# A change to a kernel

A Trainium2 kernel in raw Bass. Each change is traced through the code before it is run; then its result is given, and at the end why.

## The inputs

From the reference program:

~~~python
D_MODEL = 1024
BATCH = 1
SEQ = 1024
DEPTH = 1
DEC_BATCH = 8
DEC_SEQ = 4
PAST_LEN = 1024
PAGE_SIZE = 128
HEAD_DIM = 64
MIX_W = D_MODEL
N_HEADS = MIX_W // HEAD_DIM
H_FOX = N_HEADS // 2
H_NSA = N_HEADS - H_FOX
NSA_KV = 2
NSA_GH = H_NSA // NSA_KV
FOX_W = H_FOX * HEAD_DIM
NSA_W = H_NSA * HEAD_DIM
KV_W = NSA_KV * HEAD_DIM
CMP_LEN = 32
CMP_STRIDE = 16
CMP_HID = 4 * HEAD_DIM
SEL_LEN = 64
N_SELECT = 16
WINDOW = 512
Q_BLOCK = 128
N_BUCKETS = 32
MAX_DISTANCE = 128
D_FF = ((8 * D_MODEL // 3 + 127) // 128) * 128
CONV_W = 3
FORGET_BIAS = 4.0
IN_COLS = 3 * FOX_W + H_FOX + NSA_W + 6 * KV_W + 3 * H_NSA
EPS = 1e-6
NEG = -1e30
TINY = 1e-30
FORCE_SCORE = 1e4
SCALE = HEAD_DIM ** -0.5
kernel_name = 'hymba_fox_nsa_convffn_step'
_drawn_inputs = setup_inputs
def setup_inputs(seed: int = 0) -> dict:
    key = jax.random.key(seed)
    ks = jax.random.split(key, 24)
    n_pages = PAST_LEN // PAGE_SIZE
    n_used = DEC_BATCH * n_pages
    n_pool = n_used + max(1, n_used // 4)
    w_buf = min(WINDOW, PAST_LEN)
    def nrm(k, shape, s=1.0):
        return s * jax.random.normal(k, shape, jnp.float32)
    page_table = jax.random.permutation(ks[0], n_pool)[:n_used].reshape(DEC_BATCH, n_pages).astype(jnp.int32)
    return {
        'x_prompt': nrm(ks[1], (BATCH, SEQ, D_MODEL)),
        'x_sample': nrm(ks[2], (DEC_BATCH, DEC_SEQ, D_MODEL)),
        'cache_fox_kv': nrm(ks[3], (DEPTH, n_pool, PAGE_SIZE, 2, H_FOX, HEAD_DIM)),
        'cache_fox_logf': jax.nn.log_sigmoid(FORGET_BIAS + nrm(ks[4], (DEPTH, n_pool, PAGE_SIZE, H_FOX))),
        'cache_nsa_kv': nrm(ks[5], (DEPTH, n_pool, PAGE_SIZE, 4, NSA_KV, HEAD_DIM)),
        'state_win_kv': nrm(ks[6], (DEPTH, DEC_BATCH, w_buf, 2, NSA_KV, HEAD_DIM)),
        'state_conv': nrm(ks[7], (DEPTH, DEC_BATCH, CONV_W - 1, D_FF)),
        'page_table': page_table,
        'norm1_g': 1.0 + nrm(ks[8], (DEPTH, D_MODEL), 0.05),
        'w_in': nrm(ks[9], (DEPTH, D_MODEL, IN_COLS), D_MODEL ** -0.5),
        'b_forget': FORGET_BIAS + nrm(ks[10], (DEPTH, H_FOX), 0.1),
        'cmp_pos': nrm(ks[11], (DEPTH, 2, CMP_LEN, HEAD_DIM), 0.1),
        'cmp_w1': nrm(ks[12], (DEPTH, 2, CMP_LEN * HEAD_DIM, CMP_HID), (CMP_LEN * HEAD_DIM) ** -0.5),
        'cmp_b1': nrm(ks[13], (DEPTH, 2, CMP_HID), 0.01),
        'cmp_w2': nrm(ks[14], (DEPTH, 2, CMP_HID, HEAD_DIM), CMP_HID ** -0.5),
        'out_norm_g': 1.0 + nrm(ks[15], (DEPTH, MIX_W), 0.05),
        'w_out': nrm(ks[16], (DEPTH, MIX_W, D_MODEL), MIX_W ** -0.5),
        'norm2_g': 1.0 + nrm(ks[17], (DEPTH, D_MODEL), 0.05),
        'w_gu': nrm(ks[18], (DEPTH, D_MODEL, 2 * D_FF), D_MODEL ** -0.5),
        'conv_w': nrm(ks[19], (DEPTH, CONV_W, D_FF), CONV_W ** -0.5),
        'conv_b': nrm(ks[20], (DEPTH, D_FF), 0.01),
        'w_down': nrm(ks[21], (DEPTH, D_FF, D_MODEL), D_FF ** -0.5),
        'rel_bias': nrm(ks[22], (N_BUCKETS, H_NSA), 0.3),
        'final_norm_g': 1.0 + nrm(ks[23], (D_MODEL,), 0.05),
    }
def setup_inputs(seed=0):
    import zlib
    import numpy as np
    out = dict(_drawn_inputs(seed))
    spreads = {}
    factors = {'cmp_b1': 6.128, 'conv_b': 8.0}
    for name, (base, spread) in spreads.items():
        noise = np.random.default_rng([zlib.crc32(name.encode()), seed]).standard_normal(out[name].shape)
        drawn = base * np.exp(spread * noise) if base else spread * noise
        out[name] = jnp.asarray(drawn.astype(out[name].dtype))
    for name, factor in factors.items():
        out[name] = (out[name] * factor).astype(out[name].dtype)
    return out
~~~

## The kernel

This version passes the check below. Parts that the changes do not touch are left out, as marked.

~~~python
import math
from contextlib import ExitStack
import numpy as np
import concourse.bass as bass
from concourse import mybir
F32 = mybir.dt.float32
BF16 = mybir.dt.bfloat16
FR = mybir.dt.float32r
I32 = mybir.dt.int32
ALU = mybir.AluOpType
ACT = mybir.ActivationFunctionType
AX = mybir.AxisListType.X
ds = bass.ds
P = 128
D = 1024
T = 1024
NB, NQ = 8, 4
NS = NB * NQ
# ... lines 19 to 21 left out
HD = 64
H = 8
G = 2
GH = H // G
# ... lines 26 to 28 left out
NC = T // NSTR - 1
NSEL = T // HD + 1
WIN = 512
NBK = 32
FF = 2816
NF = FF // P
EPS = 1e-6
NEG = -1e30
C_QF, C_KF, C_VF, C_F, C_QN, C_NSA, C_WIN, C_GATE, C_END = 0, 512, 1024, 1536, 1544, 2056, 2568, 2824, 2848
# ... lines 38 to 44 stand in the diff
    def __init__(self, eng, sem):
        self.eng, self.sem, self.done, self.at = eng, sem, 0, 0
    def enter(self, i, per):
        self.at, self.k, self.per = self.done + i * per, 0, per
# ... lines 49 to 51 left out
        self.at, self.k = self.done, 0
# ... lines 53 to 72 left out
    def sb(self, name, shape, dt=F32):
        return self.stack.enter_context(self.nc.sbuf_tensor(name, shape, dt))
# ... lines 75 to 78 left out
    def sem(self, name):
        self.sems.append(self.nc.alloc_semaphore(name))
        return self.sems[-1]
    def block(self):
        return self.stack.enter_context(self.nc.Block())
def split(ph, name, shape):
    return ph.sb(f"{name}_hi", shape, FR), ph.sb(f"{name}_lo", shape, FR)
# ... lines 86 to 91 left out
def front(c):
# ... lines 93 to 95 left out
    seqs = lambda b: first_seq[b + 1] - first_seq[b]
    turn_of = lambda q: next((b, 1, q - first_seq[b], 1) for b in range(NBAT) if first_seq[b] <= q < first_seq[b + 1])
    steps = [(b, k, a) for b in range(NBAT) for k in range(2) for a in range(2)]
    turns = [(b, k, s, half) for b in range(NBAT) for k in range(2) for s in range(seqs(b)) for half in range(2)]
    number = {t: n for n, t in enumerate(turns)}
    during = {m: [] for m in range(-1, len(steps))}
    for b in range(NBAT):
        for k in range(2):
            mine = [t for t in turns if t[0:2] == (b, k)]
            m = 4 * b + 2 * k - 2
            if m < 0:
                during[-1] += mine
            else:
                during[m] += mine[:SB]
                during[m + 1] += mine[SB:]
    last_of = lambda b, k: number[b, k, seqs(b) - 1, 1] + 1
    with Phase(nc) as ph:
        ro = ph.sb("ro_rows", [H, 383])
        oh = ph.sb("oh_prompt", [NBK + 1, 383])
        rel = ph.sb("rel_diff", [NBK, NBK + 1])
        one_last = ph.sb("one_last", [NBK + 1, 1])
# ... lines 117 to 133 stand in the diff
        hs = ph.sb("cmp_hidden", [P, 4, SB * G * 64])
        NPOOL = d["cache_fox_logf"].shape[1]
        lpool = ph.sb("logf_pool", [NPOOL, P, H])
# ... lines 137 to 140 left out
        tr = [ph.ps(f"cmp_tr{i}", [P, 512]) for i in range(2)]
        hid = [ph.ps(f"cmp_hid{i}", [P, 512]) for i in range(2)]
        out = ph.ps("cmp_out", [P, 2, 512])
# ... lines 144 to 149 stand in the diff
        s_id = ph.sem("fills")
        s_pe = ph.sem("table_products")
        s_v = ph.sem("table_copies")
# ... lines 153 to 156 left out
        s_small = ph.sem("cmp_small_loaded")
        s_lf = ph.sem("logf_pool_loaded")
        s_pid = ph.sem("page_ids_wide_loaded")
        s_pos = ph.sem("cmp_pos_loaded")
        s_tl = ph.sem("wide_tables_loaded")
# ... lines 162 to 165 left out
        s_wd = ph.sem("cmp_w1_split")
        s_px = ph.sem("pos_turned")
        s_pad = ph.sem("cmp_pads_zeroed")
        s_ph = ph.sem("pos_rounded")
        s_ps = ph.sem("pos_split")
# ... lines 171 to 180 stand in the diff
        s_kv = ph.sem("cmp_out_copied")
        s_lt = ph.sem("logf_pages_transposed")
        s_cum = ph.sem("sample_cum")
        block = ph.block()
        w1_d = d["cmp_w1"][0]
        def load_rows(eng, which, q, part):
# ... lines 187 to 191 left out
            for i in range(4):
                p = 4 * part + i
                side = slice((p % 2) * 64, (p % 2) * 64 + 64)
                src = d["cache_nsa_kv"][0, ds(pages[i], 1)].rearrange("a (n r) w g e -> (a n) r (w g) e", r=2)
                for r in range(2):
                    eng.dma_start(rows[q % SB][side, p // 2, :, r, :], src[:, r, 0:4, :]).then_inc(s_rows[part][q % SB], 16)
        def load_w1(eng, n):
            k, half = n // 2, n % 2
            if n >= 2:
                eng.wait_ge(s_wd, n - 1)
            eng.dma_start(raw[n % 2][:, :, :], w1_d[k].rearrange("(j p) n -> p j n", p=P)[:, 8 * half:8 * half + 8, :]).then_inc(s_raw[n % 2], 16)
        @block.sync
        def _(sp):
# ... lines 205 to 208 left out
            sp.wait_ge(s_pt, 48)
            for q in range(seqs(0)):
                load_rows(sp, mybir.EngineType.SP, q, 0)
# ... lines 212 to 229 stand in the diff
            sp.wait_ge(s_v, 6)
            sp.dma_start(d["rep_d"], ro[:, :].rearrange("h (a n) -> h a n", a=1).to_broadcast([H, P, 383])).then_inc(s_st, 16)
            sp.dma_start(c.misc[:, :], d["c_misc"]).then_inc(s_ms, 16)
            sp.dma_start(c.smisc[:, :], d["c_smisc"]).then_inc(s_ms, 16)
            sp.wait_ge(s_st, 16)
            for h in range(H):
# ... lines 236 to 242 stand in the diff
            sp.dma_start(c.wr[0][:, :, :], d["w_in"][0].rearrange("(k p) n -> p k n", p=P)[:, :, C_VF:C_VF + 512]).then_inc(c.s_wr[0], 16)
            sp.wait_ge(s_hid, FIRST_DONE)
# ... lines 245 to 250 left out
        def _(pool):
            pool.memset(c.ident[:, :], 0.0).then_inc(s_id, 1)
            pool.memset(rbx[:, :, :, :, :], 0.0).then_inc(s_id, 1)
            pool.wait_ge(s_id, 2)
            pool.affine_select(out=c.ident[:, :], in_=c.ident[:, :], compare_op=ALU.not_equal, fill=1.0, base=0,
                               pattern=[[-1, P]], channel_multiplier=1).then_inc(s_id, 1)
            pool.memset(c.one[:, :], 1.0).then_inc(s_id, 1)
# ... lines 258 to 279 left out
        def _(pe):
            def turn(t):
                b, k, s, half = t
                n = number[t]
                q = first_seq[b] + s
                if k == 0 and half == 0:
                    pe.wait_ge(s_rows[0][q % SB], 128 * (q // SB + 1))
                    pe.wait_ge(s_rows[1][q % SB], 128 * (q // SB + 1))
                if n >= 2:
                    pe.wait_ge(s_lo, n - 1)
                for g in range(G):
                    for a in range(2):
                        at = g * 256 + a * P
                        part = rows[q % SB][:, 2 * half + a, 2 * k + g, :, :].rearrange("p r e -> p (r e)")
                        ins = pe.transpose(tr[n % 2][:, at:at + P], part, c.ident[:, :])
# ... lines 295 to 304 stand in the diff
                    pe.wait_ge(s_g, m - 1)
                for j in range(16):
                    if b == 0 and a == 0 and j == 0:
# ... lines 308 to 316 stand in the diff
                    ins = pe.matmul(dst, wt[1], x[0], start=False, stop=(j == 15))
                    if j % 4 == 1 and between:
                        turn(between.pop(0))
# ... lines 320 to 347 stand in the diff
                if b == 1:
                    pe.wait_ge(s_cum, 1)
                for g in range(G):
                    for a in range(2):
                        rhs = hs[:, a, 0:S * G * 64].rearrange("p (s g n) -> p s g n", s=S, g=G)[:, :, g, :]
                        pe.matmul(out[g * HD:(g + 1) * HD, 0, 0:S * 64].rearrange("p (s n) -> p s n", s=S), w2[:, 0, a, :], rhs,
                                  start=(a == 0), stop=(a == 1))
                for s in range(S):
                    for g in range(G):
                        for a in range(2):
                            at = (s * G + g) * 64
                            ins = pe.matmul(out[0:64, 1, at:at + HD], hs[:, 2 + a, at:at + 64], w2[:, 1, a, :],
                                            start=(a == 0), stop=(a == 1))
                ins.then_inc(s_o, 1)
            def tables():
                pe.wait_ge(s_ld, 16 * 4)
# ... lines 364 to 377 stand in the diff
            def gathered():
                pe.wait_ge(s_lf, 16)
                pe.wait_ge(s_oh, 2)
                pe.wait_ge(s_v, 6)
                for h in range(H):
# ... lines 383 to 401 stand in the diff
                    pe.wait_ge(s_lc, 1)
                    pe.wait_ge(s_kv, 1)
                    for p in range(PAGES):
                        ins = pe.transpose(out[0:NB * H, p // 4, (p % 4) * P:(p % 4 + 1) * P], lf[:, p, :], c.ident[:, :])
# ... lines 406 to 412 left out
        def _(act):
            def round_w1(n):
                k, half = n // 2, n % 2
                act.wait_ge(s_raw[n % 2], 16 * (n // 2 + 1))
                act.activation(w1[0][:, k, 8 * half:8 * half + 8, :], raw[n % 2][:, :, :], ACT.Copy).then_inc(s_wh, 1)
            def round_rows(t):
                b, k, s, half = t
                n = number[t]
                if b:
                    act.wait_ge(s_hid, 4 * (b - 1) + 2 * k + 2)
                act.wait_ge(s_tr, n + 1)
                act.activation(kept(xt[k][0], s, half), turned(n), ACT.Copy).then_inc(s_hi, 1)
            def gelu(m):
# ... lines 426 to 451 stand in the diff
                    round_rows(t)
                gelu(m)
# ... lines 454 to 459 left out
        def _(dve):
            def rest_w1(n):
                k, half = n // 2, n % 2
                at = np.s_[:, k, 8 * half:8 * half + 8, :]
                dve.wait_ge(s_wh, n + 1)
                dve.tensor_tensor(w1[1][at], raw[n % 2][:, :, :], w1[0][at], ALU.subtract).then_inc(s_wd, 1)
            def rest_rows(t):
                b, k, s, half = t
# ... lines 468 to 473 stand in the diff
                dve.tensor_copy(c.kc[:, first_seq[b]:first_seq[b] + S, :], out[:, 0, 0:S * 64].rearrange("p (s n) -> p s n", s=S))
                dve.tensor_copy(c.vc[:, first_seq[b]:first_seq[b] + S, :], out[0:64, 1, 0:S * P].rearrange("p (s n) -> p s n", s=S)).then_inc(s_kv, 1)
            dve.wait_ge(s_id, 5)
            for k in range(2):
                for t in xt[k]:
                    for s in range(SB):
                        ins = dve.tensor_copy(t[:, s, :, :, 64:CP], c.zero[:, :].to_broadcast([P, G * 8 * (CP - 64)])
# ... lines 481 to 513 stand in the diff
            dve.tensor_scalar(pidf[:, :], pidf[:, :], pno[0:NPOOL, 0:1], None, ALU.is_equal).then_inc(s_oh, 1)
            for m in range(2, len(steps)):
# ... lines 516 to 521 stand in the diff
                    dve.wait_ge(s_lg, 1)
                    dve.tensor_copy(lf[:, :, :].rearrange("n p (b h) -> n p b h", b=NB),
                                    ps_row[:, :].rearrange("n (h b p) -> n p b h", h=H, b=NB)).then_inc(s_lc, 1)
                if m == 6:
                    dve.wait_ge(s_lt, 1)
                    dve.tensor_tensor_scan(c.cum[0:64, 0:T], c.one[0:64, :].to_broadcast([64, T]),
# ... lines 528 to 535 left out
def far_end(c):
    nc = c.nc
    at = nc.sbuf_top
    def place(name, shape, dt=F32):
        nonlocal at
        at -= 4 * math.prod(shape[1:])
        return nc.alloc_sbuf_tensor_at(name, shape, dt, offset=at)
    c.wr = [place(f"w_rows{i}", [P, KD, 512]) for i in range(2)]
    end = at
    c.ws1 = tuple(place(f"w_rows_split1_{n}", [P, KD, 512], FR) for n in ("hi", "lo"))
    at = end
# ... lines 547 to 577 left out
def project(c):
# ... lines 579 to 593 left out
    steps = [(ci, t) for ci in range(4) for t in range(NR)] + [(ci, x) for ci in (4, 5) for x in range(12)]
# ... lines 595 to 619 left out
    with Phase(nc) as ph:
        ph.far("w_rows_split1_place", [P, 2, KD, 512])
        c.at_kr = nc.sbuf_base
        ws = [split(ph, "w_rows_split0", [P, KD, 512]), c.ws1]
        c.kr = [nc.alloc_sbuf_tensor_at(f"fox_k_pages{i}", [P, QB, 2, 512], F32, offset=c.at_kr + i * 4 * QB * 2 * 512) for i in range(2)]
# ... lines 625 to 659 left out
        def split_store(eng, n, name, sems):
            j, a, m = third(ksteps[n])
            at = np.s_[j * P:(j + 1) * P, a * CH:a * CH + m]
# ... lines 663 to 666 left out
        def _(sp):
            sp.dma_start(w[1][:, :, :], w_in[:, :, C_KF:C_KF + 512]).then_inc(s_w[1], 16)
            for t in range(4, NR):
                sp.wait_ge(s_xn, t - 3)
                src = d["x_prompt"][0, t * P:(t + 1) * P, :] if t < NT else d["x_sample"].rearrange("b q n -> (b q) n")
                sp.dma_start(x[t % 4][0:ROWS[t], :], src).then_inc(c.s_x1[t % 4], 16)
# ... lines 673 to 705 left out
        def _(pe):
            def turn_x(t):
# ... lines 708 to 711 left out
                for k in range(KD):
                    ins = pe.transpose(ntp[t % 2][:, k, 0:rows], xn[t % 2][0:rows, k * P:(k + 1) * P], c.ident[0:rows, 0:rows])
                ins.then_inc(s_nt, 1)
            def transposes(n):
# ... lines 716 to 722 left out
                for j in range(nb):
                    ins = pe.transpose(tp[n % 2][:, j, 0:rows], z[s % 3][0:rows, c0 + j * P:c0 + (j + 1) * P],
                                       c.ident[0:rows, 0:rows])
                ins.then_inc(s_tr, 1)
            def product(s):
# ... lines 728 to 732 left out
                for k in range(KD):
                    if t == 0 and k % KP == 0:
                        pe.wait_ge(s_lo, PIECES * ci + k // KP + 1)
                    if rowwise[s]:
                        rows = ROWS[t]
                        ins = split_products(pe, acc[s % 2][0:rows, 0:width(ci)], c.hT, ws[ci % 2], np.s_[:, k, t * P:t * P + rows],
# ... lines 739 to 760 left out
        def _(act):
            def copy(t):
                act.wait_ge(s_nt, t + 1)
                act.activation(c.hT[0][:, :, t * P:t * P + ROWS[t]], ntp[t % 2][:, :, 0:ROWS[t]], ACT.Copy).then_inc(s_nh, 1)
            def rounded(ci, pieces):
# ... lines 766 to 768 left out
                for k in pieces:
                    at = np.s_[:, k * KP:(k + 1) * KP, 0:width(ci)]
                    act.activation(ws[ci % 2][0][at], w[ci % 2][at], ACT.Copy).then_inc(s_hi, 1)
            def evacuated(s):
# ... lines 773 to 786 left out
                if rowwise[s]:
                    rows = ROWS[t]
                    act.activation(z[s % 3][0:rows, 0:width(ci)], acc[s % 2][0:rows, 0:width(ci)], ACT.Copy).then_inc(s_z, 1)
# ... lines 790 to 799 left out
            for s, (ci, t) in enumerate(steps):
# ... lines 801 to 818 left out
                if s == FIRST_Q + 5:
                    act.wait_ge(s_la, 2)
                    act.activation(fl[:, :, 1, :], fl[:, :, 2, :], ACT.Ln, bias=1.0).then_inc(s_la, 1)
# ... lines 822 to 824 left out
        def _(dve):
# ... lines 826 to 829 left out
            def rest(t):
                dve.wait_ge(s_nh, t + 1)
                at = np.s_[:, :, t * P:t * P + ROWS[t]]
                dve.tensor_tensor(c.hT[1][at], ntp[t % 2][:, :, 0:ROWS[t]], c.hT[0][at], ALU.subtract).then_inc(s_nl, 1)
            def rests(ci, pieces):
                for k in pieces:
                    at = np.s_[:, k * KP:(k + 1) * KP, 0:width(ci)]
                    dve.wait_ge(s_hi, PIECES * ci + k + 1)
                    dve.tensor_tensor(ws[ci % 2][1][at], w[ci % 2][at], ws[ci % 2][0][at], ALU.subtract).then_inc(s_lo, 1)
            def hi_lo(n, hi, lo, src):
# ... lines 840 to 843 left out
                dve.tensor_copy(hi, src).then_inc(s_kh, 1)
                dve.wait_ge(s_kh, sum(kept(m) for m in range(n + 1)))
                dve.tensor_tensor(lo, src, hi, ALU.subtract).then_inc(s_kt, 1)
            def key_copies(n):
# ... lines 848 to 860 left out
                else:
                    dst = {"k_fox": c.kf_new[:, :, :], "nsa": c.ks_new[:, :, :], "win": c.kw_new[:, :, :]}[kind]
                    dve.tensor_copy(dst, tp[n % 2][:, 0:nb, 0:rows]).then_inc(s_kt, 1)
# ... lines 864 to 871 left out
            for s, (ci, t) in enumerate(steps):
# ... lines 873 to 897 left out
                if s == FIRST_Q + 6:
# ... lines 899 to 901 left out
                    dve.tensor_tensor(fl[:, :, 3, :], fl[:, :, 0, :], fl[:, :, 1, :], ALU.subtract).then_inc(s_lf, 1)
# ... lines 903 to 919 left out
        def _(pool):
            def key_store(n):
# ... lines 922 to 933 left out
                for w_ in range(2):
                    if kind == "k_fox":
                        dst = d["kf_d"][w_].rearrange("(j s) d n -> (s d) j n", s=2)[:, :, t * P:(t + 1) * P]
                        pool.dma_start(dst, kt[n % 2][w_][:, :, :]).then_inc(s_ks[n % 2], 16)
                    else:
                        dst = d["ks_d" if kind == "nsa" else "kw_d"][w_].rearrange("g d n -> (g d) n")[:, t * P:(t + 1) * P]
                        pool.dma_start(dst, kt[n % 2][w_][:, 0, :]).then_inc(s_ks[n % 2], 16)
            n = 0
            for s, (ci, t) in enumerate(steps):
# ... lines 943 to 947 left out
                if ci < 4 and (kind != "win" or t >= NT - WIN // P):
                    cols = 256 if kind == "win" else 512
                    pool.dma_start(out[kind](t, cols), z[s % 3][0:ROWS[t], 0:cols]).then_inc(s_o[s % 3], 16)
# ... lines 951 to 990 left out
    at = (4 * B + k) * 2 * QB
# ... lines 992 to 994 left out
def load_page(c, eng, page, rows, w, sem):
    src = c.d["cache_fox_kv"][0, ds(page, 1)].rearrange("a n w h e -> (a n) w (h e)")
    eng.dma_start(rows, src[:, w, :]).then_inc(sem, 16)
# ... lines 998 to 1002 left out
def sample_attention(c):
# ... lines 1004 to 1008 left out
    with Phase(nc) as ph:
        kr = c.kr
        vr = [t[:, :, :].rearrange("p (s g) n -> p s g n", s=QB) for t in c.wr]
        w1 = [t[:, :, :].rearrange("p a (b n) -> p (a b) n", b=2) for t in c.wr]
# ... lines 1013 to 1022 left out
        hs = ph.sb("cmp_hidden_p", [P, 4, G * NC])
# ... lines 1024 to 1027 left out
        prow = prs[:, 0:NT * 256].rearrange("p (t n) -> p t n", t=NT)
        prn = [ph.sb(f"probs_new{i}", [QR, QB, NQ]) for i in range(2)]
        pT = [ph.sb(f"probs_T{i}", [P, PAGES * QR]) for i in range(2)]
        xt = [t[:, :].rearrange("p (g f n) -> p g f n", g=G, f=8) for t in pT]
# ... lines 1032 to 1045 left out
        S = ph.ps("s_ps", [P, 3 * 512])
        C = ph.ps("c_ps", [P, 512])
        O = ph.ps("o_ps", [P, 512])
# ... lines 1049 to 1096 left out
        def _(sp):
# ... lines 1098 to 1109 left out
            sp.dma_start(prow[:, :, :], d["nsa_kv_p"][0, 0].rearrange("(t p) w g e -> p t (w g e)", p=P)[:, :, 0:256]).then_inc(s_pl, 16)
# ... lines 1111 to 1129 left out
            for half in range(2):
                cols = slice(half * T // 2, (half + 1) * T // 2)
                for g in range(G):
                    sp.dma_start(c.ca_q[g * HD:(g + 1) * HD, :, cols],
                                 d["qn_d"][g * GH:(g + 1) * GH, :, cols].rearrange("h e n -> e h n")).then_inc(c.s_cq[half], 16)
# ... lines 1135 to 1138 left out
        def _(pool):
# ... lines 1140 to 1150 left out
            def load_selected(B):
                for a in range(4):
                    v = pages_of(c, mybir.EngineType.Pool, B, a)
                    for s in range(QB):
                        for g in range(2):
                            src = d["cache_nsa_kv"][0, ds(v[s][g], 1)].rearrange("a n w g e -> (a n) (w g e)")
                            pool.dma_start(sel[:, s, 2 * a + g, :], src[:, 256:512]).then_inc(s_sl, 16)
# ... lines 1158 to 1174 left out
        def _(pe):
# ... lines 1176 to 1191 left out
            def prompt_hidden(k):
                copied(("p", k, 1))
                pe.wait_ge(c.s_w1[k], 16)
                for a in range(2):
                    m = 2 * k + a
                    dst = (O, C)[k][:, a * G * NC:(a + 1) * G * NC].rearrange("p (g n) -> p g n", g=G)
# ... lines 1198 to 1221 left out
            def fox_scores(B, k):
# ... lines 1223 to 1225 left out
                cols = slice(k * 256, (k + 1) * 256)
# ... lines 1227 to 1275 left out
            def turn(B, kind):
                x = event(B, kind)
                pe.wait_ge(s_ex, x + 1)
                for m in range(1 if kind == "w" else 2):
                    n = number[kind, B, m]
                    free(n)
                    for j in range(4):
                        p = 4 * m + j
                        ins = pe.transpose(tr[n % 2][:, j * P:(j + 1) * P], pr[x % 2][:, p * P:(p + 1) * P], c.ident[:, :])
                    ins.then_inc(s_tr, 1)
                pe.wait_ge(s_pn, x + 1)
                pe.transpose(C[0:QB * NQ, 320:320 + QR], prn[x % 2][:, :, :].rearrange("p s q -> p (s q)"), c.ident[:, :]).then_inc(s_tn, 1)
# ... lines 1288 to 1338 left out
            def cmp_turn(B):
                pe.wait_ge(s_cp, B + 1)
                pe.transpose(C[0:NC, 64:64 + QR], pc[:, :], c.ident[:, :]).then_inc(s_ct, 1)
# ... lines 1342 to 1415 left out
        def _(act):
            def copy(tags):
                for tag in tags:
                    n = number[tag]
                    if n % 2 == 1:
                        act.wait_ge(s_tr, n + 1)
                        act.activation(target(tag), tr[1][:, :].rearrange("p (j n) -> p j n", j=4), ACT.Copy).then_inc(s_ev[1], 1)
            def probs(B, kind):
# ... lines 1424 to 1426 left out
                act.activation(pr[x % 2][:, 0:n], S[:, 0:n], ACT.Exp, bias=nm[:, x:x + 1], accum_out=sm[:, x:x + 1]).then_inc(s_ex, 1)
# ... lines 1428 to 1435 left out
            for k in range(2):
                for m in (2 * k, 2 * k + 1):
                    act.wait_ge(s_pk, 2 * k + 2)
                    act.activation(hs[:, m, :], (O, C)[k][:, (m - 2 * k) * G * NC:(m - 2 * k + 1) * G * NC], ACT.Gelu_apprx_tanh, bias=c.b1[:, m:m + 1]).then_inc(s_pg, 1)
            for B in range(2):
                act.wait_ge(s_cm, B + 1)
                act.activation(pc[:, :], sc[:, :], ACT.Exp, bias=nm[:, 6 + B:7 + B], accum_out=sm[:, 6 + B:7 + B]).then_inc(s_ce, 1)
# ... lines 1443 to 1453 left out
        def _(dve):
# ... lines 1455 to 1492 left out
            def fox_max(B):
# ... lines 1494 to 1496 left out
                dve.tensor_reduce(nm[:, x:x + 1], S[:, 0:T + NQ], AX, ALU.max, negate=True).then_inc(s_mx, 1)
            def selected_max(B):
# ... lines 1499 to 1505 left out
                dve.tensor_reduce(nm[:, x:x + 1], S[:, 0:T + NQ], AX, ALU.max, negate=True).then_inc(s_mx, 1)
            def window_max(B):
# ... lines 1508 to 1512 left out
                dve.tensor_reduce(nm[:, x:x + 1], S[:, 0:WIN + NQ], AX, ALU.max, negate=True).then_inc(s_mx, 1)
# ... lines 1514 to 1568 left out
            for g in range(G):
                rows, cols = slice(g * HD, g * HD + NC), slice(g * HD, (g + 1) * HD)
# ... lines 1571 to 1596 left out
class AttentionInputs:
# ... lines 1598 to 1604 left out
        self.raw = {kind: [ph.nc.alloc_sbuf_tensor_at(f"pa_v_{kind}_raw{u}", [P, NT, 2, HD], F32, offset=at_v + (2 * n + u) * 2 * NT * HD * 4)
                           for u in range(2)] for n, kind in enumerate(kinds) if n}
# ... lines 1607 to 1616 left out
        self.bias = {kind: [ph.sb(f"pa_bias_{kind}{i}", [P, self.width[kind]]) for i in range(2)] for kind in kinds}
# ... lines 1618 to 1621 left out
        for w_ in range(2):
# ... lines 1623 to 1626 left out
        for w_ in range(2):
# ... lines 1628 to 1630 left out
    def load_fox_bias(self, sp, d, h, u):
        sp.dma_start(self.bias["fox"][u][:, :], d["nc_d"][ds(h, 1), :].to_broadcast([P, T])).then_inc(self.s_fb[u], 16)
# ... lines 1633 to 1636 left out
    def load_first(self, sp, d, u):
# ... lines 1638 to 1640 left out
        for n, kind in enumerate(("sel", "win")):
            src = d["nsa_kv_p"][0, 0, :, 3, u, :] if kind == "sel" else d["vw_d"][:, u * HD:(u + 1) * HD]
# ... lines 1643 to 1646 left out
        for kind, src in (("sel", "ks_d"), ("win", "kw_d")):
# ... lines 1648 to 1656 left out
def compressed_attention(c, pa):
    nc, d = c.nc, c.d
    with Phase(nc) as ph:
# ... lines 1660 to 1668 left out
        S = [ph.ps(f"ca_s{i}", [P, GH, P]) for i in range(2)]
        T_ = [ph.ps(f"ca_t{i}", [P, GH, P]) for i in range(2)]
        O = [ph.ps(f"ca_o{i}", [P, GH, 256]) for i in range(2)]
# ... lines 1672 to 1696 left out
        def _(pe):
# ... lines 1698 to 1705 left out
            def turn(t):
                pe.wait_ge(s_e, t + 1)
                if t >= 2:
                    pe.wait_ge(s_c, t - 1)
                for m in range(GH):
                    ins = pe.transpose(T_[t % 2][:, m, :], sc[t % 2][:, G * m:G * m + G, :].rearrange("p g n -> p (g n)"), c.ident[:, :])
                ins.then_inc(s_t, 1)
# ... lines 1713 to 1774 left out
def prompt_attention(c, pa):
# ... lines 1776 to 1815 left out
    with Phase(nc) as ph:
        q, k, v = pa.q, pa.k, pa.v
        oj = [ph.sb(f"pa_job_out{i}", [P, NT, HD]) for i in range(2)]
        width, bias, s_fb, s_nb = pa.width, pa.bias, pa.s_fb, pa.s_nb
# ... lines 1820 to 1827 left out
        S = [ph.ps(f"pa_s{i}", [P, T]) for i in range(2)]
        PT = [c.tp[:, i, :] for i in range(2)]
        O = [ph.ps(f"pa_o{i}", [P, 512]) for i in range(2)]
# ... lines 1831 to 1900 left out
        def _(pool):
# ... lines 1902 to 1913 left out
            def turn(i, last, first=False):
                for j, (u, kind) in enumerate(jobs):
                    if last and j == NJ - 1:
                        break
                    h = i + GH * u
                    pool.wait_ge(s_mg, 6 * i + j + 2)
                    pool.wait_ge(s_co, 6 * i + j + 1)
                    settled(pool, c)
                    coef = co[:, j * NT:(j + 1) * NT].rearrange("p (t a) -> p t a", a=1).to_broadcast([P, NT, HD])
                    if kind == "fox":
                        pool.tensor_tensor(c.o[:, :, ds(h * HD, HD)], oj[j % 2][:, :, :], coef, ALU.mult).then_inc(s_mg, 1)
                    else:
                        dst = c.o[:, :, ds(h * HD + D // 2, HD)]
                        pool.tensor_tensor(oj[j % 2][:, :, :], oj[j % 2][:, :, :], coef, ALU.mult).then_inc(s_mc, 1)
                        pool.wait_ge(s_mc, 4 * i + (2 * u + (kind == "win")) + 2)
                        settled(pool, c)
                        pool.tensor_tensor(dst, dst, oj[j % 2][:, :, :], ALU.add).then_inc(s_mg, 1)
                    if last:
                        continue
                    if first and j == 0:
                        split_group(1)
                        pool.wait_ge(pa.s_fv[1], 16)
                        pa.split_values(pool, v["fox"][1], pa.v_raw[1], pa.s_vs[1], 6)
                    if kind == "fox":
                        fox_free(pool, i, u)
                        pa.load_fox(pool, d, h + 1, u)
                    if kind == "sel":
                        pool.wait_ge(pa.s_fv[u], 16 * i + 32)
                        settled(pool, c)
                        pa.split_values(pool, v["fox"][u], pa.v_raw[u], pa.s_vs[u], 2 * i + u + 7)
                    if kind == "win":
                        nsa_free(pool, i, u)
                        pa.load_nsa(pool, d, h + 1, u)
# ... lines 1947 to 1950 left out
            for n in range(PJ - 1):
                rows = oj[1][:, 2 * n:2 * n + 2, :]
                coef = co[:, (NJ - 1) * NT + 2 * n:(NJ - 1) * NT + 2 * n + 2].rearrange("p (t a) -> p t a", a=1).to_broadcast([P, 2, HD])
                dst = c.o[:, 2 * n:2 * n + 2, D - HD:D]
# ... lines 1955 to 1959 left out
        def _(pe):
# ... lines 1961 to 1988 left out
            def turn(n):
                s, a, m = chunks[n]
                if n == of_unit[s][0]:
                    pe.wait_ge(s_e, s + 1)
                if n in freed_by:
                    pe.wait_ge(s_cd, freed_by[n] + 1)
                for x, (key, slot) in enumerate(slots(s)[a:a + m]):
                    at = (key - first_tile(s)) * P
                    ins = pe.transpose(bank(n)[:, x * P:(x + 1) * P], sc[s % 3][:, at:at + P], c.ident[:, :])
                ins.then_inc(s_t, 1)
# ... lines 1999 to 2086 left out
        def _(dve):
# ... lines 2088 to 2132 left out
            def last_pair(p, s, t, j):
# ... lines 2134 to 2151 left out
                dst = c.o[:, t - 1:t + 1, D - HD:D]
# ... lines 2153 to 2182 left out
def output_and_norm(c, oT, wo, gate):
# ... lines 2184 to 2186 left out
    with Phase(nc) as ph:
        raw, x, g1, g2 = c.op_raw, c.op_x, c.op_g1, c.op_g2
# ... lines 2189 to 2203 left out
        s_wd = ph.sem("w_out_rest_dve")
# ... lines 2205 to 2210 left out
        s_pe = ph.sem("op_products")
# ... lines 2212 to 2221 left out
        def _(sp):
# ... lines 2223 to 2227 left out
            for t, rows in enumerate(ROWS):
# ... lines 2229 to 2232 left out
                src = d["x_prompt"][0, t * P:(t + 1) * P, :] if t < NT else d["x_sample"].rearrange("b q n -> (b q) n")
# ... lines 2234 to 2448 left out
class DownAhead:
    def __init__(self, nc, at, s_first):
        HW, HT = D // 2, T // 2
# ... lines 2452 to 2462 left out
def gate_up(c, hT, act_T, gate, ahead):
    nc, d = c.nc, c.d
    SG = NQ + 2
    with Phase(nc) as ph:
        w, ws, s_w, s_hi, s_lo = gate.w, gate.ws, gate.s_w, gate.s_hi, gate.s_lo
        at = gate.end
# ... lines 2469 to 2490 left out
        s_ld = ph.sem("conv_tables_loaded")
        s_et = ph.sem("hist_turned")
        s_ec = ph.sem("hist_copied")
        s_g = ph.sem("gate_products")
# ... lines 2495 to 2507 left out
        s_ph = ph.sem("down_rounded_ahead")
# ... lines 2509 to 2527 left out
        def _(pe):
            def tables():
                pe.wait_ge(s_ld, 48)
                pe.transpose(E_[0][:, 0, 0:4 * NF], cw_rows[0:4 * NF, :], c.ident[0:4 * NF, 0:4 * NF]).then_inc(s_et, 1)
                for f in range(NF):
                    if f % 4 == 0:
                        pe.wait_ge(s_ec, f // 4 if f else 1)
                    ins = pe.transpose(E_[(f // 4 + 1) % 2][:, f % 4, 0:2 * NB], rows_io[0:2 * NB, f * P:(f + 1) * P],
                                       c.ident[0:2 * NB, 0:2 * NB])
                    if f % 4 == 3 or f == NF - 1:
                        ins.then_inc(s_et, 1)
# ... lines 2539 to 2712 left out
def down(c, act_T, ahead):
    nc, d = c.nc, c.d
    HW, HT, HF = D // 2, T // 2, NF // 2
    NPAIR = HT // P
# ... lines 2717 to 2719 left out
    RB = 3
    W_POOL = [len(b) > 1 for a, b, o in PRODUCTS]
    A_DVE = [len(a) > 1 for a, b, o in PRODUCTS]
    steps = [(p, k) for p in range(NPD) for k in range(HF)]
    chunk_of = {k: n for n, (a, m) in enumerate(CHUNKS) for k in range(a, a + m)}
    with Phase(nc) as ph:
        raw = [ph.sb(f"w_down_raw{i}", [P, 2, 2, HW]) for i in range(RB)]
# ... lines 2727 to 2739 left out
        s_g = ph.sem("final_gain_loaded")
# ... lines 2741 to 2744 left out
        s_pe = ph.sem("down_products")
# ... lines 2746 to 2805 left out
        def _(sp):
# ... lines 2807 to 2827 left out
            for n, t in enumerate(T2_TILES):
                sp.wait_ge(s_y, n + 1)
                dst = d["y_p"][0, t * P:(t + 1) * P, :] if t < NT else d["y_s"].rearrange("b q n -> (b q) n")
# ... lines 2831 to 3031 left out
    rel = np.zeros((NBK, NBK + 1), np.float32)
    rel[np.arange(NBK), np.arange(NBK)] = 1
# ... lines 3034 to 3065 left out
    at = 0
# ... lines 3067 to 3070 left out
    at = 0
# ... lines 3072 to 3080 left out
        c.ident = top.sb("ident", [P, P])
        c.ident16 = top.sb("ident16", [P, P], BF16)
        c.causal16 = top.sb("causal16", [P, P], BF16)
        c.one = top.sb("one", [P, 1])
# ... lines 3085 to 3193 left out
~~~

## The check

Each version is built for the chip and then run in the instruction-level simulator with its race detector on. The run must end, and the outputs must be finite and agree with the reference within bounds. A version can fail by a data race, a semaphore race, a deadlock, NaN or inf, wrong values, a read of memory that it has not written, or a refusal by the build. The simulator fills memory that was never written with NaN and refuses most reads of bytes that still belong to an earlier tile.

## Change 1, to the kernel above

~~~diff
--- before.py
+++ after.py
@@ -38,7 +38,7 @@
 ROWS = [P] * NT + [NS]
 CH = TT // 3
 SB = 3
-CP = 66
+CP = 68
 QB = 4
 QR = QB * HQ
 class Chain:
@@ -117,17 +117,17 @@
         rb = ph.sb("rb", [NBK, H])
         rba = ph.sb("rba", [NBK + 1, H])
         rbx = ph.sb("rbx", [NBK + 1, NQ, QB, H, NQ])
+        at_w1 = nc.sbuf_base
         w1 = split(ph, "cmp_w1_split", [P, 2, 16, 256])
+        at_k1 = at_w1 + 4 * 16 * 256
+        ohs = nc.alloc_sbuf_tensor_at("table_sample", [NBK + 1, NQ, 451], F32, offset=at_k1)
+        ohc = nc.alloc_sbuf_tensor_at("table_compressed", [NBK + 1, 16, P], F32, offset=at_k1 + 4 * 8 * 256)
         rows = [ph.far(f"cmp_rows{i}", [P, 4, 4, 2, HD]) for i in range(SB)]
         raw = [ph.far(f"cmp_w1_raw{i}", [P, 8, 256]) for i in range(2)]
         xt_first = [ph.far(f"cmp_rows_T0_{n}", [P, SB, G, 8, CP], FR) for n in ("hi", "lo")]
         w2 = c.w2
         pos = ph.sb("cmp_pos_sb", [2 * 16, P])
-        pos_s = ph.sb("cmp_pos_split", [P, 2, 16, 2], FR)
-        prow = ph.sb("cmp_bias_rows", [3, 512])
-        flat = [t[0:NBK + 1, :, :].rearrange("p a n -> p (a n)") for t in raw]
-        ohs = flat[0][:, 0:NQ * 451].rearrange("p (q n) -> p q n", q=NQ)
-        ohc = flat[1][:, :].rearrange("p (m n) -> p m n", m=16)
+        b1 = ph.sb("cmp_b1_columns", [P, 4])
         xt = [tuple(xt_first), split(ph, "cmp_rows_T1", [P, SB, G, 8, CP])]
         norm = FirstNorm(c)
         FIRST_DONE = len(steps) - 2
@@ -144,6 +144,8 @@
         ps_row = ph.ps("ps_row", [P, 512])
         ps_s = ph.ps("ps_s", [P, 512])
         ps_r, ps_c = ps_row[:, 400:400 + H], out[:, 1, 0:16 * H].rearrange("p (m h) -> p m h", m=16)
+        ps_pos = out[:, 0, 0:32].rearrange("p (k h f) -> p k f h", k=2, h=2)
+        blocks = lambda b: 64 if b else 66
         s_pt = ph.sem("page_ids_loaded")
         s_ld = ph.sem("tables_loaded")
         s_ms = ph.sem("misc_loaded")
@@ -171,10 +173,7 @@
         s_tr = ph.sem("cmp_transposed")
         s_hi = ph.sem("cmp_rows_rounded")
         s_lo = ph.sem("cmp_rows_split")
-        s_pp = ph.sem("pos_products")
-        s_pr = ph.sem("pos_rows_copied")
-        s_bp = ph.sem("bias_products")
-        s_b1 = ph.sem("bias_copied")
+        s_b1 = ph.sem("bias_summed")
         s_hid = ph.sem("cmp_hidden_products")
         s_g = ph.sem("cmp_gelu")
         s_o = ph.sem("cmp_out_products")
@@ -212,18 +211,12 @@
             load_w1(sp, 2)
             load_w1(sp, 3)
             load_rows(sp, mybir.EngineType.SP, 2, 0)
-            sp.dma_start(pos[:, :], d["cmp_pos"][0].rearrange("k (j r) e -> (k j) (r e)", r=2)).then_inc(s_pos, 16)
+            for k in range(2):
+                sp.dma_start(b1[:, 2 * k:2 * k + 2], d["cmp_b1"][0, k].rearrange("(a p) -> p a", p=P)).then_inc(s_small, 16)
             sp.dma_start(w2[:, :, :, :], d["cmp_w2"][0].rearrange("k (a p) n -> p k a n", p=P)).then_inc(s_small, 16)
-            sp.dma_start(prow[2:3, :], d["cmp_b1"][0].rearrange("k n -> (k n)").rearrange("(a n) -> a n", a=1)).then_inc(s_small, 16)
-            for dst, src in ((rel[:, :], d["c_rel"]), (one_last[:, :], d["c_one"]), (rb[:, :], d["rel_bias"]), (oh[:, :], d["c_oh"])):
-                sp.dma_start(dst, src).then_inc(s_ld, 16)
             sp.dma_start(pid[:, :], d["page_table"].rearrange("b p -> (b p)").rearrange("(a n) -> a n", a=1).to_broadcast([NPOOL, NB * PAGES]))\
                 .then_inc(s_pid, 16)
             sp.dma_start(pno[:, :], d["c_row"]).then_inc(s_pid, 16)
-            sp.wait_ge(s_wd, 3)
-            sp.dma_start(ohs, d["c_smp"]).then_inc(s_tl, 16)
-            sp.wait_ge(s_wd, 4)
-            sp.dma_start(ohc, d["c_cmp"]).then_inc(s_tl, 16)
             sp.dma_start(lpool[:, :, :], d["cache_fox_logf"][0]).then_inc(s_lf, 16)
             for q in range(3, 5):
                 load_rows(sp, mybir.EngineType.SP, q, 0)
@@ -236,7 +229,7 @@
                 sp.dma_start(d["tb_d"][h, :, :], bass.AP(d["rep_d"].tensor, h * P * 383 + 127, [[382, P], [1, 256]])).then_inc(s_tb, 16)
             for q in range(5, NB):
                 load_rows(sp, mybir.EngineType.SP, q, 0)
-            sp.wait_ge(s_pe, 4)
+            sp.wait_ge(s_wd, 4)
             for t in range(2):
                 sp.dma_start(c.n1_x[t][:, :], d["x_prompt"][0, t * P:(t + 1) * P, :]).then_inc(c.s_x1[t], 16)
             sp.wait_ge(s_tr, len(turns))
@@ -295,10 +288,12 @@
                 ins.then_inc(s_tr, 1)
             def products(m):
                 b, k, a = steps[m]
-                S = seqs(b)
+                S, N = seqs(b), blocks(b)
                 between = list(during[m])
                 if m == 0:
-                    pe.wait_ge(s_pad, 6)
+                    pe.wait_ge(s_pad, 5)
+                if b == 0 and a == 0:
+                    pe.wait_ge(s_ps, k + 1)
                 if a == 0:
                     pe.wait_ge(s_lo, last_of(b, k))
                 if m >= 2:
@@ -308,9 +303,9 @@
                         pe.wait_ge(s_wd, 2 * k + 1)
                     if b == 0 and a == 0 and j == 8:
                         pe.wait_ge(s_wd, 2 * k + 2)
-                    cols = np.s_[:, 0:S, :, j % 8, j // 8:j // 8 + 64]
+                    cols = np.s_[:, 0:S, :, j % 8, j // 8:j // 8 + N]
                     x = [t[cols].rearrange("p s g n -> p (s g) n") for t in xt[k]]
-                    dst = hid[m % 2][:, 0:S * G * 64].rearrange("p (x n) -> p x n", n=64)
+                    dst = hid[m % 2][:, 0:S * G * N].rearrange("p (x n) -> p x n", n=N)
                     wt = [t[:, k, j, a * P:(a + 1) * P] for t in w1]
                     pe.matmul(dst, wt[0], x[0], start=(j == 0), stop=False)
                     pe.matmul(dst, wt[0], x[1], start=False, stop=False)
@@ -320,28 +315,14 @@
                 ins.then_inc(s_hid, 1)
                 for t in between:
                     turn(t)
-            def positions():
-                pe.wait_ge(s_ps, 1)
-                pe.wait_ge(s_wd, 4)
-                for k in range(2):
-                    for j in range(16):
-                        for w_ in range(2):
-                            ins = pe.matmul(out[0:2, 0, k * 256:(k + 1) * 256], pos_s[:, k, j, :], w1[w_][:, k, j, :],
-                                            start=(j == 0 and w_ == 0), stop=(j == 15 and w_ == 1))
-                ins.then_inc(s_pp, 1)
             def turn_positions():
                 pe.wait_ge(s_pos, 16)
-                pe.transpose(ps_s[:, 0:32], pos[:, :], c.ident[0:32, 0:32]).then_inc(s_px, 1)
-            def bias():
-                pe.wait_ge(s_pr, 1)
-                for m in range(4):
-                    ins = pe.matmul(out[:, 1, m:m + 1], prow[:, m * P:(m + 1) * P], c.one[0:3, :], start=True, stop=True)
-                ins.then_inc(s_bp, 1)
+                pe.transpose(out[:, 0, 0:32], pos[:, :], c.ident[0:32, 0:32]).then_inc(s_px, 1)
             def outputs(b):
                 S = seqs(b)
                 pe.wait_ge(s_g, 4 * b + 4)
                 if b == 0:
-                    pe.wait_ge(s_small, 32)
+                    pe.wait_ge(s_small, 48)
                     pe.wait_ge(s_v, 8)
                 else:
                     pe.wait_ge(s_kv, b)
@@ -364,14 +345,14 @@
                 pe.matmul(ps_r[0:NBK + 1, :], rel[:, :], rb[:, :], start=True, stop=True).then_inc(s_pe, 1)
                 pe.wait_ge(s_v, 1)
                 pe.matmul(ps_row[0:H, 0:383], rba[:, :], oh[:, :], start=True, stop=True).then_inc(s_pe, 1)
-            def wide_tables():
+            def sample_table():
                 pe.wait_ge(s_tl, 32)
                 pe.wait_ge(s_v, 5)
                 for q in range(NQ):
                     ins = pe.matmul(ps_s[:, 0:451], rbx[:, q, :, :, :].rearrange("p s h q -> p (s h q)"), ohs[:, q, :],
                                     start=(q == 0), stop=(q == NQ - 1))
                 ins.then_inc(s_pe, 1)
-                pe.wait_ge(s_b1, 1)
+            def compressed_table():
                 for m in range(16):
                     ins = pe.matmul(ps_c[:, m, :], ohc[:, m, :], rba[:, :], start=True, stop=True)
                 ins.then_inc(s_pe, 1)
@@ -383,19 +364,18 @@
                     ins = pe.matmul(ps_row[:, h * 64:(h + 1) * 64], lpool[:, :, h], pidf[:, :], start=True, stop=True)
                 ins.then_inc(s_lg, 1)
             pe.wait_ge(s_id, 5)
-            for t in during[-1]:
+            turn_positions()
+            tables()
+            sample_table()
+            for t in during[-1][:2]:
+                turn(t)
+            compressed_table()
+            for t in during[-1][2:]:
                 turn(t)
             for m, (b, k, a) in enumerate(steps):
                 products(m)
                 if b and (k, a) == (0, 0):
                     outputs(b - 1)
-                if m == 0:
-                    turn_positions()
-                if m == 1:
-                    positions()
-                    tables()
-                    bias()
-                    wide_tables()
                 if m == 3:
                     gathered()
                 if m == 6:
@@ -426,26 +406,34 @@
                 b, k, a = steps[m]
                 if b and (k, a) == (0, 0):
                     act.wait_ge(s_o, b)
-                if m == 0:
-                    act.wait_ge(s_b1, 1)
+                if b == 0:
+                    act.wait_ge(s_b1, m + 1)
                 act.wait_ge(s_hid, m + 1)
-                n = seqs(b) * G * 64
-                act.activation(hs[:, 2 * k + a, 0:n], hid[m % 2][:, 0:n], ACT.Gelu_apprx_tanh, bias=c.b1[:, 2 * k + a:2 * k + a + 1]).then_inc(s_g, 1)
+                x, N = seqs(b) * G, blocks(b)
+                act.activation(hs[:, 2 * k + a, 0:x * 64].rearrange("p (x n) -> p x n", n=64),
+                               hid[m % 2][:, 0:x * N].rearrange("p (x n) -> p x n", n=N)[:, :, 0:64], ACT.Gelu_apprx_tanh, bias=c.b1[:, 2 * k + a:2 * k + a + 1]).then_inc(s_g, 1)
+            act.dma_start(pos[:, :], d["cmp_pos"][0].rearrange("k (j r) e -> (k j) (r e)", r=2)).then_inc(s_pos, 16)
+            for dst, src in ((rel[:, :], d["c_rel"]), (one_last[:, :], d["c_one"]), (rb[:, :], d["rel_bias"]), (oh[:, :], d["c_oh"])):
+                act.dma_start(dst, src).then_inc(s_ld, 16)
             act.wait_ge(s_pt, 48)
+            act.dma_start(ohs[:, :, :], d["c_smp"]).then_inc(s_tl, 16)
+            act.dma_start(ohc[:, :, :], d["c_cmp"]).then_inc(s_tl, 16)
             load_w1(act, 0)
             load_w1(act, 1)
-            act.wait_ge(s_pad, 6)
+            act.wait_ge(s_pad, 5)
+            act.wait_ge(s_px, 1)
+            for k in range(2):
+                act.activation(xt[k][0][:, 0, 0, :, 64:66], ps_pos[:, k, :, :], ACT.Copy).then_inc(s_ph, 1)
             round_w1(0)
             round_w1(1)
             for t in during[-1] + during[0]:
                 round_rows(t)
+            act.wait_ge(s_pe, 4)
             round_w1(2)
             round_w1(3)
-            act.wait_ge(s_px, 1)
-            act.activation(pos_s[:, :, :, 0], ps_s[:, 0:32].rearrange("p (k j) -> p k j", k=2), ACT.Copy).then_inc(s_ph, 1)
+            gelu(0)
             for t in during[1]:
                 round_rows(t)
-            gelu(0)
             gelu(1)
             for m in range(2, len(steps)):
                 for t in during[m]:
@@ -468,6 +456,13 @@
                 n = number[t]
                 dve.wait_ge(s_hi, n + 1)
                 dve.tensor_tensor(kept(xt[k][1], s, half), turned(n), kept(xt[k][0], s, half), ALU.subtract).then_inc(s_lo, 1)
+            def bias_sum(m):
+                b, k, a = steps[m]
+                at = 2 * k + a
+                if m == 0:
+                    dve.wait_ge(s_small, 48)
+                dve.wait_ge(s_hid, m + 1)
+                dve.tensor_tensor(c.b1[:, at:at + 1], hid[m % 2][:, 64:65], b1[:, at:at + 1], ALU.add).then_inc(s_b1, 1)
             def results(b):
                 S = seqs(b)
                 dve.wait_ge(s_o, b + 1)
@@ -481,33 +476,33 @@
                                               .rearrange("p (g f n) -> p g f n", g=G, f=8))
                     ins.then_inc(s_pad, 1)
             dve.memset(c.cum[64:P, :], 0.0).then_inc(s_pad, 1)
-            dve.memset(prow[0:2, :], 0.0).then_inc(s_pad, 1)
-            dve.wait_ge(s_pad, 6)
-            rest_w1(0)
-            rest_w1(1)
-            for t in during[-1] + during[0]:
-                rest_rows(t)
-            rest_w1(2)
-            rest_w1(3)
-            dve.wait_ge(s_ph, 1)
-            dve.tensor_tensor(pos_s[:, :, :, 1], ps_s[:, 0:32].rearrange("p (k j) -> p k j", k=2), pos_s[:, :, :, 0], ALU.subtract).then_inc(s_ps, 1)
-            for t in during[1]:
-                rest_rows(t)
-            dve.wait_ge(s_pp, 1)
-            dve.tensor_copy(prow[0:2, :], out[0:2, 0, :]).then_inc(s_pr, 1)
+            dve.wait_ge(s_pad, 5)
+            for k in range(2):
+                dve.wait_ge(s_ph, k + 1)
+                dve.tensor_tensor(xt[k][1][:, 0, 0, :, 64:66], ps_pos[:, k, :, :], xt[k][0][:, 0, 0, :, 64:66], ALU.subtract).then_inc(s_ps, 1)
             dve.wait_ge(s_pe, 1)
             dve.tensor_scalar(rba[:, :], ps_r[0:NBK + 1, :], one_last[:, 0:1], None, ALU.add).then_inc(s_v, 1)
             dve.wait_ge(s_v, 1)
             for q in range(NQ):
                 dve.tensor_copy(rbx[:, q, :, :, q], rba[:, :].rearrange("p (s h) -> p s h", s=1).to_broadcast([NBK + 1, QB, H])).then_inc(s_v, 1)
-            dve.wait_ge(s_bp, 1)
-            dve.tensor_copy(c.b1[:, :], out[:, 1, 0:4]).then_inc(s_b1, 1)
             dve.wait_ge(s_pe, 2)
             dve.tensor_copy(ro[:, :], ps_row[0:H, 0:383]).then_inc(s_v, 1)
+            rest_w1(0)
             dve.wait_ge(s_pe, 3)
             dve.tensor_copy(c.bias_s[:, :], ps_s[:, 0:451]).then_inc(s_v, 1)
+            rest_w1(1)
+            for t in during[-1][:2]:
+                rest_rows(t)
             dve.wait_ge(s_pe, 4)
             dve.tensor_copy(c.cb[:, :, 47:63], ps_c[:, :, :].rearrange("p m h -> p h m")).then_inc(s_v, 1)
+            for t in during[-1][2:] + during[0]:
+                rest_rows(t)
+            rest_w1(2)
+            rest_w1(3)
+            bias_sum(0)
+            for t in during[1]:
+                rest_rows(t)
+            bias_sum(1)
             dve.wait_ge(s_pid, 32)
             dve.tensor_copy(pidf[:, :], pid[:, :]).then_inc(s_oh, 1)
             dve.wait_ge(s_oh, 1)
@@ -516,6 +511,8 @@
                 b, k, a = steps[m]
                 for t in during[m]:
                     rest_rows(t)
+                if b == 0:
+                    bias_sum(m)
                 if b and (k, a) == (0, 0):
                     results(b - 1)
                 if m == 4:
~~~

### Trace

1. The hunks, in order.
   - `CP` goes from 66 to 68: the width of the `xt` tiles.
   - `ohs`/`ohc` move from `raw` into the `k=1` half of `w1[0]`. `pos_s` and `prow` go, and `b1` comes.
   - `ps_pos` views `out` bank 0; `blocks(b)` gives 66 or 64.
   - Semaphores `s_pp`, `s_pr`, `s_bp` go, and `s_b1` now counts four sums.
   - SP drops the small table loads and loads `b1` twice. The wait before `n1_x` changes from `s_pe` 4 to `s_wd` 4.
   - PE: `s_pad` 5, a new `s_ps` wait, N columns per product, tables moved in front, `s_small` 48.
   - ACT: table DMAs, two position copies, a wait on `s_pe` 4, a strided gelu.
   - DVE: position remainders, `bias_sum`, reordered evacuations.

2. Do the extra columns compute the position bias? The transpose gives column `k*16+j`. `"p (k h f) -> p k f h"` with h=2, f=8 puts j = 8h+f at `xt[k][0][:, 0, 0, f, 64+h]`. Product j reads `j % 8, j // 8:j // 8 + N`, so output column 64 reads element `64 + j//8` of plane `j%8`, which is position row j. Over 16 values of j this is the sum of w1[j] times pos[j], with all three split products. The row order `(r e)` matches the 128-row chunks `(j p)`. Sequence 0, g 0 is x=0, so `hid[m % 2][:, 64:65]` is that column. The value is right.

3. Bounds. With j=15 the slice is 1:67, inside 68. `S*G*N` is at most 3*2*66 = 396 floats, inside a 512-float bank. Columns 66 and 67, and 64:68 of the other sequences, are zeroed: the pad source is `G*8*(CP-64)` wide, viewed as n=4, and fits.

4. Pad counts. Four tiles add 4 to `s_pad` and the `c.cum` memset adds 1, giving 5. The removed `prow` memset was the sixth. PE, ACT and DVE all now wait for 5. ACT writes `64:66` of the hi tiles after that wait and DVE writes the lo tiles after its own, so pads and positions are ordered.

5. Later batches keep the positions in columns 64:66 of s=0, g=0. With b≥1, N=64 and j≥8, output column 63 reads column 64. That is block 63, past `NC` = 63 valid blocks. It already lacked its second half and now holds another finite value. How it is masked lies in omitted lines; real columns 0 to 62 read at most column 63.

6. The alias. Each w1 half-tile is 2\*16\*256\*4 = 32768 bytes, so `at_k1 = at_w1 + 16384` is k=1, j=0. `ohs` takes 4*451*4 = 7216 of the 8192 bytes of piece 2. `ohc` at +8192 takes 16*128*4 = 8192, exactly piece 3. Is the base where `w1` starts? Alignment padding by the allocator is not shown; `c.at_kr = nc.sbuf_base` uses the same quantity. The k=0 pieces, rounded early, stay below `at_k1` on that base.

7. Who overwrites the tables? `round_w1(2)` and `round_w1(3)` write them, after `act.wait_ge(s_pe, 4)`. The fourth `s_pe` is the last `compressed_table` product, behind `sample_table` on PE, whose matmuls complete in order. PE reads them after `s_tl` 32, the full count of both DMAs. `w1[1]` is a separate tile.

8. `n1_x` now waits for `s_wd` 4. If it lies over `raw`, the last readers are ACT's `round_w1(3)` and then `rest_w1(3)`, whose increment is the fourth. The tables no longer live in `raw`, so `s_pe` is not needed for it.

9. Space. Near side: minus 2048 and 256, plus 16 and 768, a fall. Far side: `xt_first` grows by 768 bytes, behind `rows` and `raw`, whose offsets stay. The far total is not visible.

10. Start-up order. PE: `turn_positions` needs `s_pos`, queued first on ACT. `tables` needs `s_ld` 64, also from ACT. DVE passes `s_ph` 1 and 2 once ACT has `s_px`; then `s_pe` 1 → `s_v` 1 → four `rbx` copies (`s_v` 5) → `s_pe` 2 → `s_v` 6. `rest_w1(0)` waits for `round_w1(0)`, whose load has no wait. Then `s_pe` 3 → `s_v` 7, `rest_w1(1)`, rests of turns 0 and 1. PE turns 0 and 1 need no `s_lo`; `compressed_table` gives `s_pe` 4, and turn 2 needs `s_lo` 1, which DVE reaches before it waits for `s_pe` 4. No cycle.

11. SP: `load_w1` 2 and 3 need `s_wd` 1 and 2, both before DVE needs the rows of sequence 2. `b1` twice and `w2` make `s_small` 48, sent before `load_rows` 3.

12. The middle. ACT rounds during[-1] and during[0], then pieces 2 and 3, then `gelu(0)` waits for `s_b1` 1. DVE reaches `bias_sum(0)` after `rest_w1(3)` and `s_hid` 1. PE's products(1) contains the turns of during[1]; their `s_lo` needs rests of rows that ACT rounds before `gelu(0)`, which needs `s_hid` 1 and `s_b1` 1. products(2) needs `s_g` 1 and `s_ps` 2. For m=2 and 3 the loop calls `bias_sum(m)` after the row rests, and gelu waits for m+1. Last: m=4 and up have no bias wait, `c.b1` being complete.

13. Bank `hid[m % 2]`: `bias_sum` reads it, then gelu reads after `s_b1`; products(m+2) waits for that gelu. The three engines are serial there.

14. Bank 0 of `out`. PE writes it, and the ACT copies for k=0 and k=1 follow `s_px`. DVE waits for only `s_ph` 1 and then reads `ps_pos[:, 0]`, while ACT may still be reading `ps_pos[:, 1]` in the same bank and partitions. Is that a fault? No bytes are written by either, so there is no data race over data. The Trainium skill's PSUM page states that simultaneous ACT and VectorE reads of one bank × quadrant raise a collision, reads included. No wait orders this pair. Whether the simulator's detector counts two reads is not shown; this remains open.

15. Other writers of `out`: bank 1 gets `compressed_table`, read by DVE before `s_v` 8. `outputs(0)` waits for `s_g` 4 and `s_v` 8, behind both engines' position reads. `ps_row` is written again only after `s_v` 1, and later after `s_v` 6.

16. Operands. ACT copies PSUM into a float32r tile with shapes [P, 8, 2] on both sides. `bias_sum` has one PSUM and one SBUF input. Each `b1` load has a 4-byte last run, so it lowers to one descriptor per element, 256 in all, which is slow but far below 65,535. Columns 2k+a agree with gelu's bias column. No removed name is used in the printed lines.

17. Weighing. Values, counts and order close. The riskiest new access is the table alias in `w1[0]`, closed by `act.wait_ge(s_pe, 4)` before `round_w1(2)`. The open point is the unordered pair of reads of `out` bank 0 in step 14, which would be a bank conflict if reads count. The likelier forecast is a pass.

Verdict before the run: it passes the check (chance of passing: 71 in 100).

### Result

The version failed with a data race.

~~~text
PsumBankConflict: PSUM bank conflict (core 0): DVE READ(cmp_out) and the earlier Activation READ(cmp_out) both use PSUM bank 4, partitions 0-31, and nothing orders them: the earlier instruction is Activation instruction #11 and engine DVE is only synchronized with Activation instructions through #10.
Prior Instruction I-2266 : ACT Activation out=[dt.float32r@cmp_rows_T1_hi_set+64:[[3264, 128], [68, 8], [1, 2]]] in=[dt.float32@cmp_out_set+16:[[1024, 128], [1, 8], [8, 2]], 0, 1, 0] func=ActivationFunctionType.Copy  update:S[pos_rounded]++1
Current Instruction I-2421 : DVE TensorTensor wait:S[pos_rounded]>=1 out=[dt.float32r@cmp_rows_T0_lo_set+64:[[3264, 128], [68, 8], [1, 2]]] in=[dt.float32@cmp_out_set:[[1024, 128], [1, 8], [8, 2]], dt.float32r@cmp_rows_T0_hi_set+64:[[3264, 128], [68, 8], [1, 2]]] op=AluOpType.subtract  update:S[pos_split]++1
~~~

## Trying a fix

Step 14 found this fault: DVE I-2421 reads bank 4 (`cmp_out`, partitions 0-31) after `pos_rounded` 1, ordered through Activation #10 only; the earlier Activation #11, I-2266, is the `k=1` position copy. The first DVE read must wait for both increments.

~~~diff
--- before.py
+++ after.py
@@ -479,5 +479,5 @@
             dve.wait_ge(s_pad, 5)
             for k in range(2):
-                dve.wait_ge(s_ph, k + 1)
+                dve.wait_ge(s_ph, 2)
                 dve.tensor_tensor(xt[k][1][:, 0, 0, :, 64:66], ps_pos[:, k, :, :], xt[k][0][:, 0, 0, :, 64:66], ALU.subtract).then_inc(s_ps, 1)
             dve.wait_ge(s_pe, 1)
~~~

With `s_ph` at 2 both ACT copies have completed before either DVE read of `ps_pos`, so the two engines no longer share the bank unordered. ACT makes both increments back to back after `s_pad` 5 and `s_px` 1, neither of which needs `s_ps`, so no cycle arises. Counts and space are unchanged. The remaining risk is a second fault hidden by the early stop, in the unseen far-side placement or in left-out lines; a pass is likelier. Chance of passing: 80 in 100.

The patched version passed the check.

The run confirms that waiting for both ACT copies removes the conflict and that no further fault was hidden behind it in the simulator; the patched version was not run on a chip. The patch cures the fault. It gives up only the overlap of the first DVE subtraction with the second ACT copy, which was the conflict itself. All else in the change stays.

## Why change 1 failed

The deciding rule is that two engines may not access one PSUM bank × quadrant at once, two reads of disjoint bytes included. The Trainium skill's PSUM page states it and adds that colliding reads mostly return wrong data; a chip would be harmed when the two reads overlap in time. Before the change, a single ACT copy read all the positions out of `ps_s`, so DVE's wait for `s_ph` 1 covered the whole read.

The trace in hindsight. Step 14 found the exact pair, cited the rule that includes reads and saw that no wait orders it, then left it open: "Whether the simulator's detector counts two reads is not shown". Step 17 turned that doubt into a likely pass, and its "Values, counts and order close" is false for the order of these two reads. The check runs with the race detector on, and the rule makes read against read an error on the chip, so the point called for a forecast of failure.

Step 4 holds for the pads against the position columns, which are SBUF writes. Step 10 follows `s_ph` 1 and 2 rightly for progress, which is a different question from which engines share a bank. Step 13 shows the order that was wanted here: for `hid`, gelu waits for `s_b1`.

Step 6 left the alignment of the alias unanswered, and the patched version passes with the same alias.

To carry over. When one engine makes several accesses to a PSUM bank × quadrant and another engine starts on it after a count of them, check that each access which the count leaves out is ordered after the other engine's access by some other wait. Otherwise the count, or another wait before the other engine's access, must cover it, even if the bytes are disjoint and both sides only read.
